# A change to a kernel

A Trainium2 kernel in raw Bass. Each change is traced through the code before it is run; then its result is given, and at the end why.

## The inputs

From the reference program:

~~~python
D_MODEL = 1024
BATCH = 1
SEQ = 512
DEPTH = 2
CHUNK = 64
Q_BLOCK = 128
N_A_LAYERS = DEPTH // 2
N_B_LAYERS = DEPTH - N_A_LAYERS
A_HEADS = 8
A_HEAD_DIM = D_MODEL // (2 * A_HEADS)
B_HEADS = 16
B_HEAD_DIM = D_MODEL // B_HEADS
LEFT_CHUNKS = 8
BAND_CHUNKS = LEFT_CHUNKS + 1
MAX_REL_DIST = 256
D_FF = -(-8 * D_MODEL // (3 * 256)) * 256
ROPE_THETA = 10000.0
LN_EPS = 1e-5
SUBLN_EPS = 1e-5
DEEPNORM_ALPHA = (2 * DEPTH) ** 0.25
DEEPNORM_BETA = (8 * DEPTH) ** -0.25
N_META = 16
EPS = 1e-6
HG_HEADS = 4
HG_DIM = 128
HG_WIDTH = HG_HEADS * HG_DIM
RET_HEADS = 4
RET_DK = 32
RET_DV = 64
RET_QK_WIDTH = RET_HEADS * RET_DK
RET_V_WIDTH = RET_HEADS * RET_DV
ROPE_BASE = 10000.0
LRU_WIDTH = 256
LRU_BLOCKS = 4
LRU_BLOCK = LRU_WIDTH // LRU_BLOCKS
LRU_CONV = 4
LRU_C = 8.0
D_MIX = HG_WIDTH + RET_V_WIDTH + LRU_WIDTH
IN_COLS = sum(IN_SIZES)
IN_SPLITS = tuple(int(s) for s in np.cumsum(IN_SIZES)[:-1])
D_FF_2 = 2816
FFN_CONV = 3
_drawn_inputs = setup_inputs
def setup_inputs(seed=0):
    out = dict(first_inputs(seed))
    for name, value in second_inputs(seed + 1).items():
        if name != "x":
            out[name + "_2"] = value
    return out
def setup_inputs(seed=0):
    import zlib
    import numpy as np
    out = dict(_drawn_inputs(seed))
    spreads = {}
    factors = {'a_subln_g': 4.776,
     'b_rel_bias': 4.545,
     'hg_lb_logits_2': 8.0,
     'hg_norm_g_2': 4.875,
     'ret_norm_g_2': 6.869,
     'lru_gate_a_b_2': 64.0,
     'lru_gate_i_b_2': 33.25,
     'norm_ffn_g_2': 2.955,
     'ffn_conv_b_2': 5.587,
     'final_norm_g_2': 8.014,
     'lru_conv_b_2': 5.985}
    for name, (base, spread) in spreads.items():
        noise = np.random.default_rng([zlib.crc32(name.encode()), seed]).standard_normal(out[name].shape)
        drawn = base * np.exp(spread * noise) if base else spread * noise
        out[name] = __import__('jax').numpy.asarray(drawn.astype(out[name].dtype))
    for name, factor in factors.items():
        out[name] = (out[name] * factor).astype(out[name].dtype)
    return out
~~~

## The kernel

This version passes the check below. Parts that the changes do not touch are left out, as marked.

~~~python
import math
from contextlib import ExitStack
import numpy as np
import concourse.bass as bass
from concourse import mybir
D = 1024
T = 528
META = 16
FF = 2816
NF = FF // 128
ALPHA = 4.0 ** 0.25
RAW = 2
# ... lines 13 to 19 left out
def mixer_column(name):
    base = {"hq": 0, "hf": 512, "v": 1024, "hg": 1536, "rq": 2048, "rk": 2176, "rv": 2304, "rg": 2560, "lx": 2816, "ly": 3072}
# ... lines 22 to 26 left out
    u, at = 3, 0
# ... lines 28 to 91 left out
    at, n = {}, 0
# ... lines 93 to 95 left out
        at[name] = n
        n += k
    return at, n
CI, CM, CG, CB, CPA, CPR, CE = 0, 128, 256, 384, 512, 640, 768
# ... lines 100 to 111 left out
        self.engine, self.n, self.passed = engine, 0, {}
    def wait_ge(self, sem, value):
        if self.passed.get(id(sem), 0) < value:
            self.engine.wait_ge(sem, value)
            self.passed[id(sem)] = value
    def up(self, *event):
        self.n += 1
        if self.counts.counted:
            assert self.counts.value[event] == (self.sem, self.n), event
        else:
            assert event not in self.counts.value, event
            self.counts.value[event] = (self.sem, self.n)
        return self.sem, 1
# ... lines 125 to 145 left out
        self.at = 0
# ... lines 147 to 154 left out
        for _ in range(n):
            self.slot()
    def finish(self):
        for w in self.works:
            for _ in w[0]:
                pass
# ... lines 161 to 166 stand in the diff
    a = 1024 * p + 248
    return [(a, 0, 264), (a + 264, 264, T)]
def rope_slots(g):
    return (15, 23, 31, 39) if g else (30, 32, 34, 39)
def attention_steps(g):
    return 34 if g == 3 else 48
# ... lines 173 to 180 left out
HV = [(META, 264), (264, T)]
def tokens(s):
    first = (META - 2 if s == 6 else META) if s >= 6 else 0
    return [(first, 264), (264, T)]
# ... lines 185 to 191 left out
def in_bank(b, c0, c1):
    return 512 * b + c0 - META, c0, c1
NAT = [(META + 128 * i, META + 128 * i + 128) for i in range(4)]
NAT5 = [(0, META)] + NAT
def build(nc, wts, xT, mT, pp, cst, cstm, tA, tR, causal, biasT, gates, out, spill):
    F = mybir.dt.float32
# ... lines 198 to 206 left out
    with ctx:
# ... lines 208 to 211 left out
        X = sb("X", [128, 8, T])
        XH = sb("XH", [128, 8, T], R)
        XL = sb("XL", [128, 8, T], R)
# ... lines 215 to 218 left out
        C = sb("C", [128, CN])
        rstd = sb("rstd", [128, T])
# ... lines 221 to 223 left out
        TM = sb("tmp", [128, 4, T])
        tmp = [TM[:, i, :] for i in range(4)]
        P = ctx.enter_context(nc.psum_tensor("P", [128, 4096], F))
# ... lines 227 to 247 left out
        SQ = sb("SQ", [128, 6, T], F, ph)
        ph.close()
        GHH = sb("GHH", [128, NF, T], R, ph)
        GHL = sb("GHL", [128, NF, T], R, ph)
        ph.close()
        GH = sb("GH", [128, 8, T], R, ph)
        GL = sb("GL", [128, 8, T], R, ph)
        VI = sb("VI", [128, 5, 512], F, ph)
        VR = sb("VR", [128, 5, 256], F, ph)
        maskw = sb("masks", [128, 216], mybir.dt.int32, ph)
        rmask = sb("rmask", [128, 128], F, ph)
        tab = sb("tab", [128, 4, T], F, ph)
        gw = sb("gw", [128, 4, 128], F, ph)
        hA, hB, hK = (sb(n, [128, T], F, ph) for n in ("hA", "hB", "hK"))
        Qs, Gs, QAs, KBs = ([sb(f"{n}{i}", [128, T], F, ph) for i in range(2)] for n in ("hQ", "hG", "hQA", "hKB"))
        KT = sb("KT", [128, 512], F, ph)
        S = sb("S", [128, 4, 128], F, ph)
        SC = sb("SC", [128, 512], F, ph)
        SD = sb("SD", [128, 144], F, ph)
# ... lines 267 to 270 left out
        masks = maskw[:, :].bitcast(U8).rearrange("p (l c) -> p l c", l=6)
        scd = SC[:, :].rearrange("p (j c) -> p j c", c=128)
        Xf = X[:, :, :].rearrange("p k t -> p (k t)")
        LX = [Xf[:, (T + 3) * n:(T + 3) * (n + 1)] for n in range(2)]
        la, li = (X[:, 3, :], X[:, 5, :]), (X[:, 4, :], tmp[3])
        lth = [LX[n][:, 0:T] for n in range(2)]
# ... lines 277 to 281 left out
        pe_done, act_done, dve_done, pool_done = (semaphore(n + "_done") for n in ("pe", "act", "dve", "pool"))
# ... lines 283 to 291 left out
        at = Counts()
        pe, act, dve, pool, sp = (Line(at, s) for s in (pe_done, act_done, dve_done, pool_done, None))
        ident = C[:, CI:CI + 128]
# ... lines 295 to 302 left out
        C1 = slice(META, T)
# ... lines 304 to 307 left out
        def bank(b, n=512):
            return P[:, 512 * b:512 * b + n]
        def pair_bank(p):
            return P[:, 1024 * p + 248:1024 * p + 248 + T]
# ... lines 312 to 327 left out
        def half(src, sz, c0):
            return src[:, c0:T].rearrange("p (n h s) -> p n h s", h=2, s=sz)
        def sp_program(nc, e):
# ... lines 331 to 353 left out
            for hf, (a, b) in enumerate(HV):
                for m in range(0, 8, 2):
                    sp.wait_ge(*at("final", m + 1, hf))
                    nc.sync.dma_start(out[:, m:m + 2, a - META:b - META], X[:, m:m + 2, a:b]).then_inc(out_stored[m % 4 // 2], 16)
            for i in range(2):
                sp.wait_ge(out_stored[i], 64)
        def pool_program(nc, e):
# ... lines 361 to 370 left out
            nc.gpsimd.dma_start(X[:, :, 0:META], mT).then_inc(meta_loaded, 16)
# ... lines 372 to 382 left out
            for l in range(2):
# ... lines 384 to 400 left out
                pool.wait_ge(*at("ht", l, 0))
                nc.gpsimd.memset(hB[:, :], 1.0).then_inc(*pool.up("hB", l, 1))
                for h in range(2, 4):
                    pool.wait_ge(*at("ht", l, h - 1))
# ... lines 405 to 409 left out
        def pe_program(nc, e):
# ... lines 411 to 419 left out
            def part(u, k, segs, xh, xl, kx, c0, start, stop, loose=False):
                s = u % NS
                for i, (wb, xb) in enumerate(((WL, xh), (WH, xl), (WH, xh))):
                    for a, x0, x1 in segs:
                        ins = nc.tensor.matmul(P[:, a:a + x1 - x0], wb[:, s, 128 * k:128 * k + 128],
                                               xb[:, kx, x0 - c0:x1 - c0], start=start and i == 0, stop=stop and i == 2,
                                               skip_group_check=loose)
# ... lines 427 to 489 left out
            def wide_tokens(u, p, event, slot):
                pe.wait_ge(*at("wlo", u))
                for j, (b, tiles) in enumerate(((2 * p, NAT[0:2]), (2 * (1 - p), [(0, META)]), (2 * p + 1, NAT[2:4]))):
                    take(b)
                    for k in range(8):
                        if k == 4:
                            pe.wait_ge(*at("wlo", u + 1))
                        for n, (c0, c1) in enumerate(tiles):
                            o = P[0:c1 - c0, 512 * b + 256 * n:512 * b + 256 * n + 256]
                            for i, (xb, wb) in enumerate(((XL, WH), (XH, WL), (XH, WH))):
                                ins = nc.tensor.matmul(o, xb[:, k, c0:c1], wb[:, (u + k // 4) % NS, 256 * (k % 4):256 * (k % 4) + 256],
                                                       start=n == 0 and k == 0 and i == 0, stop=k == 7 and i == 2,
                                                       skip_group_check=True)
# ... lines 503 to 509 left out
            def values_of(layer, g, u, slot):
                pe.wait_ge(*at("wlo", u))
                pe.wait_ge(*at("wlo", u + 1))
                for b in range(2):
                    take(b)
                    for k in range(8):
                        for n in range(2):
                            c0, c1 = NAT[2 * b + n]
                            o = P[:, 512 * b + 256 * n:512 * b + 256 * n + 256]
                            for i, (xb, wb) in enumerate(((XL, WH), (XH, WL), (XH, WH))):
                                ins = nc.tensor.matmul(o, xb[:, k, c0:c1], wb[:, (u + k // 4) % NS, 256 * (k % 4):256 * (k % 4) + 256],
                                                       start=n == 0 and k == 0 and i == 0, stop=k == 7 and i == 2,
                                                       skip_group_check=True)
# ... lines 523 to 618 left out
            def layer_norm(s, tiles, us, xh, xl, c0):
# ... lines 620 to 646 left out
                def beside(m, kt):
                    if last == 2:
                        if m == 6 and kt == 3:
                            mean(0)
                        elif m == 7 and kt == 2:
                            var(0, *range(8))
                    elif kt == 3:
                        mean(0)
                    elif kt == 11:
# ... lines 656 to 676 left out
                def between(phase, k):
                    if s == 3:
                        if phase == 0 and k in (1, 2):
                            var(1, 2 * k + 2, 2 * k + 3)
                        elif phase == 1 and k % 4 == 3:
                            sums(1, *range(k - 3, k + 1))
                    elif phase == 0:
                        if k == 2:
                            mean(1)
                        elif k >= 4:
# ... lines 687 to 693 left out
            def out_and_norm(s, u, work, oh, ol, ev):
                more = 0 if s else 2
                out_first(u, work, oh, ol, range(6), [one(n) for n in range(more)] + [one(ln_bank(s, i)) for i in range(3)], (ev,), META, s, more)
                def tiles(i, r):
                    if i < 3:
                        finish_tile(u + more + i, r, oh, ol, (6, 7), (ev,), META)
                    elif i < 3 + more:
                        pe.wait_ge(*at("wlo", u + 2 + i))
                        for k in range(2):
                            ins = part(u + 2 + i, k, r, oh, ol, 6 + k, META, k == 0, k == 1)
                        ins.then_inc(*pe.up("unit", u + 2 + i))
                    else:
                        tile(u + more + i, r, oh, ol, c0=META)
                return layer_norm(s, tiles, ((u + more + 6,), (u + more + 7,)), oh, ol, META)
# ... lines 708 to 718 left out
            def feed_forward(l, between):
# ... lines 720 to 729 left out
                return layer_norm(1 + 2 * l, lambda m, r: down(UD, m, r, HH, HL, "hl", l, META), (range(UD + 21, UD + 24),), HH, HL, META)
# ... lines 731 to 820 left out
                        take(b)
                        half_tile(s, m, hf, us[m - 8 + last], pair_of(m % 3, s)[hf], xh, xl, 0, beside if hf and m == 8 - last else None)
                        give((b,), ("res", s, m, hf))
                def between(phase, k):
                    if phase == 0 and k == 3:
                        sums(1)
                return between if s < 7 else sums(1)
# ... lines 828 to 850 stand in the diff
                    c, o = META + 128 * j, 2048 + 128 * j
                    nc.tensor.matmul(P[0:64, o + 64:o + 128], KBs[0][:, c:c + 64], QAs[0][:, c + 64:c + 128],
                                     start=(j == 0), stop=False, skip_group_check=True)
                for j in range(4):
                    for b in (0, 64):
                        c, o = META + 128 * j + b, 2048 + 128 * j + b
                        ins = nc.tensor.matmul(P[b:b + 32, o + 32:o + 64], KBs[1][:, c:c + 32], QAs[1][:, c + 32:c + 64],
# ... lines 858 to 871 stand in the diff
                take(4)
                v = slice(128 * h, 128 * h + 128)
                nc.tensor.matmul(P[:, 2048:2176], KT[0:16, 384:512], VI[0:16, 0, v], start=True, stop=False, skip_group_check=True)
                for j in range(3):
                    ins = nc.tensor.matmul(P[:, 2176 + 128 * j:2304 + 128 * j], KT[:, 128 * j:128 * j + 128], VI[:, 1 + j, v],
                                           start=False, stop=(j == 2), skip_group_check=True)
                ins.then_inc(*pe.up("hkv", l, h))
# ... lines 879 to 881 left out
                pe.wait_ge(*at("hsc", l, h))
                pe.wait_ge(*at("hd1", l, h, 7))
                take(6, 7)
                o = 1024 * 3 + 248
                nc.tensor.matmul(P[:, o:o + META], VI[0:16, 0, v], SD[0:16, 128:144], start=True, stop=False, skip_group_check=True)
                for j in range(4):
                    c0 = META + 128 * j
# ... lines 889 to 895 stand in the diff
                yield
                pe.wait_ge(*at("hsq", l, h))
                take(4, 5)
                ones_sum(ones_head, tmp[2], two(2), True, True).then_inc(*pe.up("hms", l, h))
                give((4, 5), ("hln", l, h))
                for _ in range(5):
                    yield
# ... lines 903 to 920 left out
            def ret_scores(l):
# ... lines 922 to 928 left out
                for n in range(2):
# ... lines 930 to 935 left out
                    for j in range(4):
                        c = META + 128 * j
                        for hf in range(2):
                            rows = slice(64 * n + 32 * hf, 64 * n + 32 * hf + 32)
                            o = 512 * (6 + hf) + 128 * j
                            ins = nc.tensor.matmul(P[:, o:o + 128], RK[rows, c:c + 128], RQ[rows, c:c + 128],
                                                   start=(j == 0), stop=(j == 3), skip_group_check=True)
# ... lines 943 to 947 left out
                nc.tensor.transpose(P[0:16, 2944:3072], RK[:, 0:16], ident)
                for j in range(3):
                    ins = nc.tensor.transpose(P[:, 2560 + 128 * j:2688 + 128 * j], RK[:, META + 128 * j:META + 128 * j + 128], ident)
# ... lines 951 to 953 left out
            def ret_values(l):
                pe.wait_ge(*at("rkt", l))
                pe.wait_ge(*at("rv", l, 2))
                for i in range(2):
                    take(5)
                    for j in (2 * i, 2 * i + 1):
                        o = 2560 + 256 * (j % 2)
                        k, v = (KTr[:, 128 * j - 128:128 * j], VR[:, j, :]) if j else (KTr[0:16, 384:512], VR[0:16, 0, :])
                        ins = nc.tensor.matmul(P[:, o:o + 256], k, v, start=(j % 2 == 0), stop=(j % 2 == 1), skip_group_check=True)
# ... lines 963 to 966 left out
                for n in range(2):
# ... lines 968 to 971 left out
                    for hf in range(2):
                        hh, s0 = 2 * n + hf, 64 * hf
                        nc.tensor.matmul(P[s0:s0 + 64, o:o + META], VR[:, 0, 64 * hh:64 * hh + 64], SMr[:, hh, :],
                                         start=True, stop=False, skip_group_check=True)
                    for j in range(4):
                        c0 = META + 128 * j
                        for a, b in segments(c0, c0 + 128):
                            for hf in range(2):
                                hh, s0 = 2 * n + hf, 64 * hf
                                nc.tensor.matmul(P[s0:s0 + 64, o + a:o + b], VR[:, 1 + j, 64 * hh:64 * hh + 64],
                                                 SCr[:, hh, a - META:b - META], start=(a == 264), stop=False, skip_group_check=True)
                            for hf in range(2):
                                hh, s0 = 2 * n + hf, 64 * hf
                                rows = slice(32 * hh, 32 * hh + 32)
                                ins = nc.tensor.matmul(P[s0:s0 + 64, o + a:o + b], Sr[rows, j, 64 * hh:64 * hh + 64], RQ[rows, a:b],
                                                       start=False, stop=True, skip_group_check=True)
# ... lines 988 to 1007 left out
            def mixer(l, between):
# ... lines 1009 to 1011 left out
                for n, name in enumerate(("hf", "hq", "hg")):
# ... lines 1013 to 1055 left out
        def act_program(nc, e):
            act.begin(e)
            done = [0]
            def high_half(a):
                nc.scalar.activation(WH[:, 0, a:a + 512], raw[:, 0, a:a + 512], ACT.Copy).then_inc(*act.up(*(("whi", 0) if a else ("whi0",))))
            def highs(upto):
                while done[0] <= min(upto, NU - 1):
# ... lines 1063 to 1068 left out
                    nc.scalar.activation(WH[:, u % NS, 0:length(u)], raw[:, u // 2 % RAW, a:a + length(u)], ACT.Copy
                                         ).then_inc(*act.up("whi", u))
            def pair_a(p):
                for n in range(10):
                    i, lane = n // 2, n % 2
                    b0, ke = 2 + 2 * lane, 128 * (n // 2 + 1)
                    if n < 8:
# ... lines 1076 to 1079 left out
                        elif p:
# ... lines 1081 to 1086 left out
                    if n >= 2:
# ... lines 1088 to 1091 left out
                        nc.scalar.activation(turned(aTs[lane], i),
                                             bank(6, 128 * i + 128).rearrange("p (j c) -> p j c", c=128), ACT.Copy
# ... lines 1094 to 1107 left out
                for lane in range(2):
                    act.wait_ge(*at("anorm", p, lane))
                    nc.scalar.activation(OH[:, 2 * p + lane, :], tmp[lane][:, 0:512], ACT.Copy).then_inc(*act.up("oh", 2 * p + lane))
                    yield
            def layer_a():
# ... lines 1113 to 1116 left out
                def high_part(g, k):
                    for n, at_k in enumerate(rope_slots(g)):
                        if k == at_k + 1:
# ... lines 1120 to 1122 left out
                            nc.scalar.activation(AH[g % 2][:, n, :], rope_buffers(g, n)[0], ACT.Copy).then_inc(*act.up("ah", g, n))
                for g in range(4):
                    work = Weave(48, (pair_a(g - 1), 26)) if g else Weave(48)
                    for n in range(4):
# ... lines 1127 to 1135 left out
                        nc.scalar.activation(rope_buffers(g, n)[0], bank(bank_a(g, n)), ACT.Copy, scale=0.125 if n < 2 else 1.0
# ... lines 1137 to 1141 left out
                    for b in range(2):
# ... lines 1143 to 1146 left out
                        for n in (2 * b, 2 * b + 1):
                            nc.scalar.activation(VN[:, n, vc:vc + 256], v_psum(n), ACT.Copy).then_inc(*act.up("v", 0, g, n))
                    highs(U + 6 * g + 5 + NS)
                    work.finish()
            def layer_norm(s, ver, units, last):
# ... lines 1152 to 1162 left out
                def root(hf):
                    a, b = HV[hf]
                    act.wait_ge(*at("var", s, 7, hf))
                    nc.scalar.activation(rstd[:, a:b], bank(var_bank(hf))[:, a - META:b - META], ACT.Ln, bias=eps5).then_inc(*act.up("ln", s, hf))
# ... lines 1167 to 1177 left out
                if s == 3:
# ... lines 1179 to 1185 left out
                    for m in range(8):
# ... lines 1187 to 1190 left out
                        elif m == 3:
                            highs(top + 3)
                        elif m == 4:
# ... lines 1194 to 1200 left out
                for m in range(8):
# ... lines 1202 to 1204 left out
                    elif m == 3:
                        highs(top + 4 - last)
                    elif m >= 5:
# ... lines 1208 to 1228 left out
            def feed(s, m, hf):
                a, b = tokens(s)[hf]
                act.wait_ge(*at("rnm", s, m, hf))
                nc.scalar.activation(XH[:, m, a:b], tmp[m % 4][:, a:b], ACT.Copy).then_inc(*act.up("xh", s + 1, m, hf))
            def feed_forward(l):
                U = first[f"f{l}"]
                for n in range(2 * NF):
# ... lines 1236 to 1238 left out
                    elif n == 0:
# ... lines 1240 to 1246 left out
                    if n % 2:
                        act.wait_ge(*at("mul", l, m))
                        nc.scalar.activation(HH[:, m, :], tmp[m % 4][:, 0:512], ACT.Copy).then_inc(*act.up("hh", l, m))
# ... lines 1250 to 1257 left out
            def group_b(g):
                for n in range(10):
# ... lines 1260 to 1269 left out
                    for hf in range(2):
                        if n >= 2:
# ... lines 1272 to 1275 left out
                            nc.scalar.activation(turned(aTB[lane][hf], i),
                                                 bank(bank_t(g, hf), 128 * i + 128).rearrange("p (j c) -> p j c", c=128), ACT.Copy
                                                 ).then_inc(*act.up("bT", g, n - 2, hf))
                    yield
                for lane in range(2):
                    act.wait_ge(*at("bpv", g, lane))
                    nc.scalar.activation(OH2[:, 2 * g + lane, :], bank(3 + 2 * lane), ACT.Copy).then_inc(*act.up("oh2", 2 * g + lane))
                    yield
            def layer_b():
# ... lines 1285 to 1287 left out
                for g in range(4):
                    for n in range(4):
# ... lines 1290 to 1296 left out
                        nc.scalar.activation(BH[g % 2][:, n, :], bank(bank_a(g, n)), ACT.Copy, scale=0.125 if n < 2 else 1.0
# ... lines 1298 to 1304 left out
                    for b in range(2):
                        work.slots(8)
                        act.wait_ge(*(at("unit", U + 6 * g + 5) if b else at("vhalf", 1, g)))
                        for n in (2 * b, 2 * b + 1):
                            nc.scalar.activation(VB[:, n, vc:vc + 256], v_psum(n), ACT.Copy).then_inc(*act.up("v", 1, g, n))
# ... lines 1310 to 1318 left out
            def residual(s, units, last):
# ... lines 1320 to 1347 left out
                for m in range(8):
# ... lines 1349 to 1353 left out
                    elif m == 4:
# ... lines 1355 to 1358 left out
            def hgrn(l, h):
                for _ in range(7):
                    yield
                act.wait_ge(*at("hc", l, h, 4))
                if h:
                    act.wait_ge(*at("hpv", l, h - 1))
                else:
                    act.wait_ge(*at("hz1", l))
# ... lines 1367 to 1383 stand in the diff
                if h:
                    act.wait_ge(*at("gl", l, h - 1))
                nc.scalar.activation(tmp[2], pair_bank(3), ACT.Square).then_inc(*act.up("hsq", l, h))
                nc.scalar.activation(QAs[0][:, :], pair_bank(3), ACT.Copy).then_inc(*act.up("ho", l, h))
                yield
                act.wait_ge(*at("hms", l, h))
                nc.scalar.preload_act_table_set("natural_log_exp_and_others")
# ... lines 1391 to 1397 left out
                nc.scalar.activation(GH[:, h, :], tmp[2], ACT.Copy).then_inc(*act.up("gh", l, h))
# ... lines 1399 to 1424 left out
            def lru_gate(l):
                for n in range(2):
                    act.wait_ge(*at("la7", l, n))
                    nc.scalar.activation(GH[:, 6 + n, :], hseq[n], ACT.Copy).then_inc(*act.up("gh", l, 6 + n))
                    yield
                yield
            def ret_scores(l):
# ... lines 1432 to 1434 left out
                nc.scalar.activation(KTr[:, 0:384], P[:, 2560:2944], ACT.Copy).then_inc(*act.up("rkt0", l))
                nc.scalar.activation(KTr[0:16, 384:512], P[0:16, 2944:3072], ACT.Copy).then_inc(*act.up("rkt", l))
                yield
            def ret_values(l):
                yield
                yield
                for n in range(2):
                    act.wait_ge(*at("rpv", l, n))
                    nc.scalar.activation(ro[n], pair_bank(3), ACT.Copy).then_inc(*act.up("ro", l, n))
# ... lines 1444 to 1454 left out
            def ret_gate(l):
                for n in range(2):
                    act.wait_ge(*at("rgm", l, n))
                    nc.scalar.activation(GH[:, 4 + n, :], ro[n], ACT.Copy).then_inc(*act.up("gh", l, 4 + n))
                    yield
                yield
            def mixer(l):
                U = first[f"m{l}"]
                def hf(u, p, h):
                    act.wait_ge(*at("unit", u))
                    if h:
                        act.wait_ge(*at("hp", l, h - 1, -1))
                    nc.scalar.activation(tmp[0], pair_bank(p), ACT.Sigmoid).then_inc(*act.up("hf0", l, h))
                    nc.scalar.activation(tmp[1], pair_bank(p), ACT.Sigmoid, scale=-1.0).then_inc(*act.up("hf", l, h))
# ... lines 1469 to 1475 stand in the diff
                    if h >= 2:
                        act.wait_ge(*at("hn2", l, h - 2))
                    nc.scalar.activation(Gs[h % 2][:, :], pair_bank(p), ACT.Silu).then_inc(*act.up("hg", l, h))
                def lx(u, p, n):
                    act.wait_ge(*at("unit", u))
                    act.wait_ge(spilled, 16 * (l + 1))
                    act.wait_ge(*at("lx0", l, n))
                    nc.scalar.activation(LX[n][:, 3:T + 3], pair_bank(p), ACT.Copy).then_inc(*act.up("lx", l, n))
                def raw_head(name):
                    def evict(u, p, n):
                        act.wait_ge(*at("unit", u))
                        act.wait_ge(*at("la5", l, 1))
                        nc.scalar.activation(rraw[n], pair_bank(p), ACT.Copy).then_inc(*act.up(name, l, n))
# ... lines 1489 to 1493 left out
                def ly(u, p, n):
                    act.wait_ge(*at("unit", u))
                    act.wait_ge(*at("hp", l, 3, -1))
                    nc.scalar.activation(tmp[n], pair_bank(p), ACT.Gelu_apprx_tanh).then_inc(*act.up("ly", l, n))
                def wide(name, u, p, slots):
                    dst, c = {"v0": (VI, 0), "v1": (VI, 256), "rv": (VR, 0)}[name]
                    for j, (b, n) in enumerate(((2 * p, 1), (2 * (1 - p), 0), (2 * p + 1, 3))):
                        works.slots(4 if j == 1 else 8)
                        act.wait_ge(*(at("unit", u + 1) if j == 2 else at(name, l, "part", j)))
                        if j == 1:
                            act.wait_ge(*at("vr0", l))
                            nc.scalar.activation(dst[0:META, 0, c:c + 256], P[0:META, 512 * b:512 * b + 256], ACT.Copy
                                                 ).then_inc(*act.up(name, l, j))
                        else:
                            nc.scalar.activation(dst[:, n:n + 2, c:c + 256], bank(b).rearrange("p (n c) -> p n c", c=256), ACT.Copy
                                                 ).then_inc(*act.up(name, l, j))
                evicts = {"hf": hf, "hq": hq, "hg": hg, "lx": lx, "rq": raw_head("rq"), "rk": raw_head("rk"), "rg": rg, "ly": ly}
                for n, evict in enumerate((hf, hq, hg)):
# ... lines 1512 to 1527 left out
            def conv_glu(l):
                U = first[f"g{l}"]
                a0, a1 = tokens(4 + 2 * l)[0][0], tokens(5 + 2 * l)[0][0]
                for n in range(2 * NF):
# ... lines 1532 to 1546 left out
                    else:
                        act.wait_ge(*at("gmul", l, m))
                        nc.scalar.activation(GHH[:, m, a1:], tmp[2 * m % 4][:, a1:], ACT.Copy).then_inc(*act.up("ghh", l, m))
# ... lines 1550 to 1558 left out
            for k in range(8):
                act.wait_ge(x_loaded[k], 16)
                nc.scalar.activation(XH[:, k, C1], X[:, k, C1], ACT.Copy).then_inc(*act.up("xh", 0, k))
# ... lines 1562 to 1579 left out
        def dve_program(nc, e):
# ... lines 1581 to 1641 left out
            def layer_a():
# ... lines 1643 to 1656 left out
                for g in range(4):
                    work = Weave(48, (pair_a(g - 1), 26)) if g else Weave(48)
                    for k in range(0 if g else 24, 48):
# ... lines 1660 to 1662 left out
                        for n, at_k in enumerate(rope_slots(g)):
                            if k == at_k:
                                rotate(g, n)
                            elif k == at_k + 3:
# ... lines 1667 to 1669 left out
            def layer_norm(s, ver, tiles, last):
                order = tile_order(s)
                for i, us in enumerate(tiles[:8 - last]):
# ... lines 1673 to 1683 left out
                    elif s in (0, 2):
# ... lines 1685 to 1702 left out
                def res(m, hf):
                    a, b = HV[hf]
                    x, pb = X[:, m, a:b], bank(HALF_BANK[m, hf])[:, a - META:b - META]
# ... lines 1706 to 1715 left out
                def centre(hf, *ms):
                    a, b = HV[hf]
                    pb = bank(mean_bank(s, hf))[:, a - META:b - META]
# ... lines 1719 to 1764 left out
                for m in range(10):
# ... lines 1766 to 1773 left out
                    elif 5 <= m < 9:
# ... lines 1775 to 1864 left out
            def group_b(g):
                def biased(n):
# ... lines 1867 to 1869 left out
                    both = X[:, k:k + 2, META:META + ke]
                    dve.wait_ge(*at("bs", g, n))
                    for hf in range(2):
# ... lines 1873 to 1876 left out
                        elif g:
# ... lines 1878 to 1907 left out
            def layer_b():
# ... lines 1909 to 1918 left out
                for g in range(4):
                    work = Threads((group_b(g), 33, 3, attention_steps(g)))
                    for k in range(attention_steps(g)):
# ... lines 1922 to 1924 left out
                        elif k == 4:
                            lows(U + 6 * g + 3 + NS)
                        elif g == 3 and k == 18:
                            lows(U + 23 + NS)
                        elif g < 3 and k > 16:
                            if k % 8 == 1 and k > 17:
                                low_part(g + 1, k // 8 - 3)
                            elif k % 8 == 2:
# ... lines 1933 to 1943 left out
            def output_tail(U, work):
                for k in range(30):
# ... lines 1946 to 1948 left out
                    elif k in (8, 14):
# ... lines 1950 to 1984 left out
            def hgrn(l, h):
                lbv = lbvs[l]
                Q, K, A, B = Qs[h % 2], hK, hA, hB
                def prep(lev):
                    b, sz, c0 = lev % 2, 1 << lev, 0 if lev < 4 else META
                    qa, kb = QAs[b], KBs[b]
                    Av, Bv, Qv, Kv, QAv, KBv = (half(x, sz, c0) for x in (A, B, Q, K, qa, kb))
                    if lev == 0:
                        dve.wait_ge(*at("hq", l, h))
                        dve.wait_ge(*at("hB", l, h))
                        dve.wait_ge(*at("hp", l, h, -1))
                        if h:
                            dve.wait_ge(*at("hn1", l, h - 1))
                    if lev >= 2:
                        dve.wait_ge(*at("hs", l, h, lev - 2))
                    if lev:
                        dve.wait_ge(*at("hA", l, h, lev - 1))
                    if lev < 2 and h == 0:
                        nc.vector.tensor_tensor(qa[:, :], Q[:, :], A[:, :], ALU.mult).then_inc(*dve.up("hd1" if lev else "hp", l, h, lev))
                    else:
                        nc.vector.tensor_tensor(QAv[:, :, 1, :], Qv[:, :, 1, :], Av[:, :, 1, :], ALU.mult
                                                ).then_inc(*dve.up("hd1" if lev else "hp", l, h, lev))
                    if h == 0 and 0 < lev < 3:
                        nc.vector.tensor_tensor(kb[:, :], K[:, :], B[:, :], ALU.mult).then_inc(*dve.up("hp", l, h, lev))
                    elif lev:
                        nc.vector.tensor_tensor(KBv[:, :, 0, :], Kv[:, :, 0, :], Bv[:, :, 0, :], ALU.mult).then_inc(*dve.up("hp", l, h, lev))
                    nb = (T - c0) // (2 * sz)
                    ea = Av[:, :, 1, sz - 1:sz].broadcast_to([128, nb, sz])
                    dve.wait_ge(*at("hp", l, h, lev))
                    nc.vector.tensor_tensor(Bv[:, :, 0, :], Bv[:, :, 0, :], ea, ALU.mult).then_inc(*dve.up("hBl", l, h, lev))
                    eb = Av[:, :, 0, sz - 1:sz].broadcast_to([128, nb, sz])
                    dve.wait_ge(*at("hBl", l, h, lev))
# ... lines 2017 to 2023 stand in the diff
                    dve.wait_ge(*at("hst", l, h - 1, 3))
                nc.vector.tensor_scalar(A[:, :], tmp[0], lbv[:, 4 + h:5 + h], lbv[:, h:h + 1], ALU.mult, ALU.add
                                        ).then_inc(*dve.up("hz", l, h))
                nc.vector.tensor_scalar(K[:, :], tmp[1], lbv[:, 4 + h:5 + h], float(128 ** -0.5), ALU.mult, ALU.mult
                                        ).then_inc(*dve.up("hp", l, h, -1))
# ... lines 2029 to 2038 stand in the diff
                            dve.wait_ge(mask_loaded, 16 * (l + 1))
# ... lines 2040 to 2055 stand in the diff
                if h:
                    dve.wait_ge(*at("hpv", l, h - 1))
                nc.vector.tensor_scalar(S[:, 0, :], bank(4, 128), 1.0, None, ALU.mult).then_inc(*dve.up("hst", l, h, 0))
                for j in range(1, 4):
                    dve.wait_ge(*at("hst", l, h, j - 1))
                    nc.vector.scalar_tensor_tensor(S[:, j, :], S[:, j - 1, :], A[:, META + 128 * j - 1:META + 128 * j],
                                                   P[:, 2048 + 128 * j:2176 + 128 * j], ALU.mult, ALU.add
# ... lines 2063 to 2068 left out
                nc.vector.scalar_tensor_tensor(tmp[2], QAs[0][:, :], par("hgn", l), tmp[2], ALU.mult, ALU.mult
# ... lines 2070 to 2078 left out
            def lru(l):
                def conv(n):
# ... lines 2081 to 2085 left out
                    nc.vector.tensor_scalar(y, x[:, 3:T + 3], cw(3), par("lcb", 2 * l + n), ALU.mult, ALU.add).then_inc(*dve.up("lc", l, n, 0))
                    for j in range(3):
                        dve.wait_ge(*at("lc", l, n, j))
                        nc.vector.scalar_tensor_tensor(y, x[:, j:j + T], cw(j), y, ALU.mult, ALU.add
# ... lines 2090 to 2215 left out
            def conv_glu(l):
                U = first[f"g{l}"]
                a0, a1 = tokens(4 + 2 * l)[0][0], tokens(5 + 2 * l)[0][0]
                for n in range(2 * NF):
# ... lines 2220 to 2228 left out
                    nc.vector.scalar_tensor_tensor(y[:, a0 + 1:T], p[:, a0:T - 1], w(1), y[:, a0 + 1:T], ALU.mult, ALU.add).then_inc(*dve.up("conv1", l, n))
                    dve.wait_ge(*at("conv1", l, n))
                    nc.vector.scalar_tensor_tensor(y[:, a0 + 2:T], p[:, a0:T - 2], w(0), y[:, a0 + 2:T], ALU.mult, ALU.add).then_inc(*dve.up("conv", l, n))
# ... lines 2232 to 2270 left out
        at.counted = True
# ... lines 2272 to 2287 left out
def constants():
# ... lines 2289 to 2303 left out
    for lev in range(-1, 5):
        b = 1 << max(lev, 0)
        on = s == t if lev < 0 else (s < t) & (s // (2 * b) == t // (2 * b)) & (s // b != t // b)
        blk = on[0:32, 0:32]
        m[:, lev + 1, 0:128] = np.tile(blk, (4, 4))
        if lev < 4:
            m[0:16, lev + 1, 128:144] = blk[0:16, 0:16]
    inv = (f(10000.0) ** (-np.arange(0, 64, 2, dtype=f) / f(64))).astype(f)
    ang = np.arange(512, dtype=f)[:, None] * inv[None, :]
    co, si = np.cos(ang).T, np.sin(ang).T
    ta = np.stack([np.concatenate([co] * 4), np.concatenate([-si, si, -si, si])], 1).astype(f)
    th = (f(10000.0) ** (-np.linspace(0.0, 1.0, 16, dtype=f))).astype(f)
    ang = np.arange(T, dtype=f)[:, None] * th[None, :]
    co, si = np.cos(ang).T, np.sin(ang).T
    h = np.arange(4, dtype=np.float64)
    lg = np.repeat(np.log1p(-np.exp2(-5.0 - h)), 32)[:, None] * np.arange(T)
# ... lines 2320 to 2332 left out
def pack_params(p):
    at, n = param_columns()
# ... lines 2335 to 2337 left out
    def tiles(a):
        return a.reshape(-1, 128).T
# ... lines 2340 to 2348 left out
    put("retn", np.concatenate([p["ret_norm_g_2"]] * 2, 1).T)
# ... lines 2350 to 2357 left out
def kernel(**inputs):
# ... lines 2359 to 2366 left out
    c, masks, ta, tr, causal = constants()
# ... lines 2368 to 2392 left out
~~~

## The check

Each version is built for the chip and then run in the instruction-level simulator with its race detector on. The run must end, and the outputs must be finite and agree with the reference within bounds. A version can fail by a data race, a semaphore race, a deadlock, NaN or inf, wrong values, a read of memory that it has not written, or a refusal by the build. The simulator fills memory that was never written with NaN and refuses most reads of bytes that still belong to an earlier tile.

## Change 1, to the kernel above

~~~diff
--- before.py
+++ after.py
@@ -161,6 +161,8 @@
 def mixer_threads(hgrn, lru, ret_scores, ret_values, lru_gate, ret_gate):
     return Threads((lru(), 10, 30, 94), (hgrn(0), 16, 1, 57), (hgrn(1), 16, 54, 102), (hgrn(2), 16, 98, 146), (hgrn(3), 16, 145, 193),
                    (ret_scores(), 6, 112, 142), (ret_values(), 8, 157, 185), (ret_gate(), 3, 182, 197), (lru_gate(), 3, 188, 206))
+def level_area(lev):
+    return 2192 if lev == 0 else 2048
 def one(b):
     return [(512 * b, META, T)]
 def two(p):
@@ -828,23 +830,26 @@
             def hgrn(l, h):
                 Q = Qs[h % 2]
                 yield
-                for lev in range(-1, 5):
-                    b = lev % 2
-                    qa, kb = (Q, hK) if lev < 0 else (QAs[b], hK if lev == 0 else KBs[b])
-                    pe.wait_ge(*at("hp", l, h, lev))
-                    pe.wait_ge(*at("hq", l, h))
+                for levels in ((-1, 0), (1,), (2,), (3,), (4,)):
                     take(4)
-                    for j in range(4):
-                        for r in range(0, 128, 32):
-                            c, o = META + 128 * j + r, 2048 + 32 * j
-                            ins = nc.tensor.matmul(P[r:r + 32, o:o + 32], kb[:, c:c + 32], qa[:, c:c + 32],
-                                                   start=(j == 0), stop=(j == 3), skip_group_check=True)
-                    if lev < 4:
-                        ins = nc.tensor.matmul(P[0:16, 2176:2192], kb[:, 0:16], qa[:, 0:16], start=False, stop=True,
-                                               skip_group_check=True)
-                    ins.then_inc(*pe.up("hs", l, h, lev))
+                    for lev in levels:
+                        qa, kb = (Q, hK) if lev < 0 else (QAs[lev % 2], hK if lev == 0 else KBs[lev % 2])
+                        area = level_area(lev)
+                        pe.wait_ge(*at("hp", l, h, lev))
+                        pe.wait_ge(*at("hq", l, h))
+                        for j in range(4):
+                            for r in range(0, 128, 32):
+                                c, o = META + 128 * j + r, area + 32 * j
+                                ins = nc.tensor.matmul(P[r:r + 32, o:o + 32], kb[:, c:c + 32], qa[:, c:c + 32],
+                                                       start=(j == 0 and lev != 0), stop=(j == 3), skip_group_check=True)
+                        if lev < 4:
+                            ins = nc.tensor.matmul(P[0:16, area + 128:area + 144], kb[:, 0:16], qa[:, 0:16], start=False, stop=True,
+                                                   skip_group_check=True)
+                        ins.then_inc(*pe.up("hs", l, h, lev))
                     give((4,), ("hc", l, h, lev))
                     yield
+                    if lev == 0:
+                        yield
                 pe.wait_ge(*at("hp", l, h, 6))
                 take(4)
                 for j in range(4):
@@ -858,14 +863,14 @@
                                                start=(j == 0 and b == 64), stop=(j == 3), skip_group_check=True)
                 ins.then_inc(*pe.up("hs", l, h, 6))
                 give((4,), ("hsc", l, h))
-                yield
                 pe.wait_ge(*at("hp", l, h, 7))
                 take(5)
-                nc.tensor.transpose(P[0:16, 2944:3072], KBs[1][:, 0:16], ident)
+                nc.tensor.transpose(P[0:16, 2944:3072], hK[:, 0:16], ident)
                 for j in range(3):
-                    ins = nc.tensor.transpose(P[:, 2560 + 128 * j:2688 + 128 * j], KBs[1][:, META + 128 * j:META + 128 * j + 128], ident)
+                    ins = nc.tensor.transpose(P[:, 2560 + 128 * j:2688 + 128 * j], hK[:, META + 128 * j:META + 128 * j + 128], ident)
                 ins.then_inc(*pe.up("ht", l, h))
                 give((5,), ("hkt", l, h))
+                yield
                 yield
                 pe.wait_ge(*at("hkt", l, h))
                 pe.wait_ge(*at(f"v{h // 2}", l, 2))
@@ -889,7 +894,7 @@
                     for a, b in segments(c0, c0 + 128):
                         nc.tensor.matmul(P[:, o + a:o + b], VI[:, 1 + j, v], SC[:, a - META:b - META],
                                          start=(a == 264), stop=False, skip_group_check=True)
-                        ins = nc.tensor.matmul(P[:, o + a:o + b], S[:, j, :], QAs[1][:, a:b], start=False, stop=True,
+                        ins = nc.tensor.matmul(P[:, o + a:o + b], S[:, j, :], Q[:, a:b], start=False, stop=True,
                                                skip_group_check=True)
                 ins.then_inc(*pe.up("hpv", l, h))
                 give((6, 7), ("ho", l, h))
@@ -1367,17 +1372,17 @@
                 for r in range(0, 128, 32):
                     nc.scalar.activation(scd[r:r + 32, :, r:r + 32], SD[r:r + 32, 0:128].rearrange("p (j c) -> p j c", c=32), ACT.Copy
                                          ).then_inc(*act.up("hsd", l, h, r))
+                act.wait_ge(*at("ht", l, h))
+                if h:
+                    act.wait_ge(*at("hkv", l, h - 1))
+                nc.scalar.activation(KT[:, 0:384], P[:, 2560:2944], ACT.Copy).then_inc(*act.up("hkt0", l, h))
+                nc.scalar.activation(KT[0:16, 384:512], P[0:16, 2944:3072], ACT.Copy).then_inc(*act.up("hkt", l, h))
                 act.wait_ge(*at("hs", l, h, 6))
                 pb = bank(4).rearrange("p (j c) -> p j c", c=128)
                 for i, (r0, r1, c) in enumerate(((0, 32, 32), (64, 96, 96), (0, 64, 64))):
                     nc.scalar.activation(scd[r0:r1, :, c:c + r1 - r0], pb[r0:r1, :, c:c + r1 - r0], ACT.Copy
                                          ).then_inc(*act.up(*(("hsc", l, h) if i == 2 else ("hs6", l, h, i))))
                 yield
-                act.wait_ge(*at("ht", l, h))
-                if h:
-                    act.wait_ge(*at("hkv", l, h - 1))
-                nc.scalar.activation(KT[:, 0:384], P[:, 2560:2944], ACT.Copy).then_inc(*act.up("hkt0", l, h))
-                nc.scalar.activation(KT[0:16, 384:512], P[0:16, 2944:3072], ACT.Copy).then_inc(*act.up("hkt", l, h))
                 yield
                 yield
                 act.wait_ge(*at("hpv", l, h))
@@ -1469,7 +1474,7 @@
                 def hq(u, p, h):
                     act.wait_ge(*at("unit", u))
                     if h >= 2:
-                        act.wait_ge(*at("hp", l, h - 2, 7))
+                        act.wait_ge(*at("hpv", l, h - 2))
                     nc.scalar.activation(Qs[h % 2][:, :], pair_bank(p), ACT.Silu).then_inc(*act.up("hq", l, h))
                 def hg(u, p, h):
                     act.wait_ge(*at("unit", u))
@@ -2017,7 +2022,8 @@
                     nc.vector.tensor_tensor(Av[:, :, 1, :], Av[:, :, 1, :], eb, ALU.mult).then_inc(*dve.up("hA", l, h, lev))
                 def merge(lev):
                     n = 144 if lev < 4 else 128
-                    nc.vector.copy_predicated(SD[:, 0:n], masks[:, lev + 1, 0:n], P[:, 2048:2048 + n]).then_inc(*dve.up("hc", l, h, lev))
+                    a = level_area(lev)
+                    nc.vector.copy_predicated(SD[:, 0:n], masks[:, lev + 1, 0:n], P[:, a:a + n]).then_inc(*dve.up("hc", l, h, lev))
                 dve.wait_ge(*at("hf", l, h))
                 dve.wait_ge(*at("lb", l))
                 if h:
@@ -2029,10 +2035,14 @@
                 dve.wait_ge(*at("hz", l, h))
                 prep(0)
                 yield
-                for lev in range(-1, 5):
-                    dve.wait_ge(*at("hs", l, h, lev))
-                    if lev == -1:
-                        if h:
+                prep(1)
+                yield
+                for levels in ((-1, 0), (1,), (2,), (3,), (4,)):
+                    for lev in levels:
+                        dve.wait_ge(*at("hs", l, h, max(lev, 0)))
+                        if lev >= 0:
+                            dve.wait_ge(*at("hc", l, h, lev - 1))
+                        elif h:
                             dve.wait_ge(*at("hpv", l, h - 1))
                             dve.wait_ge(*at("hsd", l, h - 1, 96))
                         else:
@@ -2040,16 +2050,15 @@
                             nc.vector.memset(SC[:, :], 0.0).then_inc(*dve.up("hz1", l))
                             nc.vector.memset(SD[:, :], 0.0).then_inc(*dve.up("hz2", l))
                             dve.wait_ge(*at("hz2", l))
-                    else:
-                        dve.wait_ge(*at("hc", l, h, lev - 1))
-                    merge(lev)
+                        merge(lev)
                     prep(lev + 2)
-                    yield
-                dve.wait_ge(*at("hs", l, h, 6))
+                    if lev < 4:
+                        yield
                 dve.wait_ge(*at("hA", l, h, 6))
-                nc.vector.tensor_tensor(KBs[1][:, 0:META + 384], K[:, 0:META + 384], B[:, 0:META + 384], ALU.mult
+                nc.vector.tensor_tensor(K[:, 0:META + 384], K[:, 0:META + 384], B[:, 0:META + 384], ALU.mult
                                         ).then_inc(*dve.up("hp", l, h, 7))
-                nc.vector.tensor_tensor(QAs[1][:, META:T], Q[:, META:T], A[:, META:T], ALU.mult).then_inc(*dve.up("hd1", l, h, 7))
+                nc.vector.tensor_tensor(Q[:, META:T], Q[:, META:T], A[:, META:T], ALU.mult).then_inc(*dve.up("hd1", l, h, 7))
+                yield
                 yield
                 yield
                 dve.wait_ge(*at("hkv", l, h))
~~~

### Trace

1. The hunks, in order.
- `level_area(lev)`: PSUM column 2192 for level 0, 2048 otherwise, both in bank 4.
- PE `hgrn` loop: levels -1 and 0 share one `take(4)`/`give`; level 0 loses `start`; one extra `yield`.
- PE tail: one `yield` moves from before the transposes to after them; the transposes read `hK` instead of `KBs[1]`.
- PE `hpv` matmul reads `Q` instead of `QAs[1]`.
- ACT `hgrn`: the `KT` copies from bank 5 move ahead of the `hs 6` copies.
- ACT `hq` waits on `hpv` of h-2 instead of `hp 7`.
- DVE `merge` reads `level_area(lev)`.
- DVE loop: `prep(1)` moves ahead; merges -1 and 0 are grouped; the wait on `hs 6` is removed; the last products go in place into `K` and `Q`.

2. Does level 0 fit bank 4? Level -1 covers 2048..2192 and level 0 covers 2192..2336, with its meta block at 2320..2336. Bank 4 ends at 2560, so the areas are disjoint and inside it.

3. Does level 0 without `start` add onto stale data? The Trainium skill, "PSUM — Partial Sum Buffer", states that a first matmul clears the written-bits of the whole bank on the quadrants it writes, and that a later matmul overwrites where the bit is clear. Level -1, j=0, starts with r=0, 32, 64, 96, so all four quadrants are cleared. Level 0's columns are then written once each, including `P[0:16, 2320:2336]`. The page warns that bits are set per quadrant and column; no column of a quadrant is written twice here. `merge(0)` reads rows 16..127 of the meta columns only under a mask that is zero there, and `pair_bank(2)` (2296..2824) has covered those columns in earlier units.

4. Bank conflict between merge and PE? `merge(-1)` waits on `hs max(-1,0)` = `hs 0`, which follows both levels. The next `take(4)` follows `give((4,), ("hc", l, h, 0))`, and `merge(0)` waits on `hc -1`, so `hc 0` covers both reads. The body of `take` is left out.

5. Prep calls: 0, 1, then `prep(lev + 2)` with lev = 0..4, giving 2..6, the same set as before. `prep(1)` writes `QAs[1]` and `KBs[1]`. For h>0 their last readers are now the previous head's level-5 matmuls, before `hs 6`. `prep(0)` waits on `hn1` of h-1, after the PE's `hms`; lines around the one that raises it are left out. That wait stands ahead of `prep(1)` on the same queue.

6. The in-place write of `K`. `K` is `hK`. PE reads `hK` at levels -1 and 0, and the DVE has waited on `hs 0` and later. DVE readers are `prep(1..6)`, each followed by `dve.wait_ge(*at("hp", l, h, lev))`, and `hA 6` comes after them. The removed wait on `hs 6` protected `KBs[1]` and `QAs[1]`, which this pair no longer writes. Values are unchanged, since `prep(6)` has read `K` and `Q` before they are scaled.

7. The in-place write of `Q[:, META:T]`. PE reads `Q` at level -1 (`hs -1`, covered by `hs 0`). The `hpv` matmul reads it after `pe.wait_ge(*at("hd1", l, h, 7))`. The segments start at `c0 = META + 128 * j`, all inside the scaled range. The next ACT write of `Qs[h % 2]` now waits on `hpv` of h-2, the last reader. For h<2 of the next layer the final residual chain lies between. This access closes.

8. New reader of `hK`: the transposes, event `ht h`. The next writer is head h+1's `tensor_scalar(K[:, :], tmp[1], ...)` raising `hp -1`. What orders it after `ht h`? Printed waits ahead of it: `hf`, `lb`, and `dve.wait_ge(*at("hst", l, h - 1, 3))` under `if h`. `hst 0` follows `dve.wait_ge(*at("hkv", l, h))`; the PE's `hkv` follows `hkt`, which waits on `ht`. The Trainium skill, "PSUM — Partial Sum Buffer", gives matmuls completing in program order, so `hkv` lies after the transposes as well. The write-after-read closes at the `hst` wait.

9. `KT` moved earlier. It still waits on `ht h` and on `hkv` of h-1, the last reader of `KT`. ACT reads bank 5 there and bank 4 next; PE's next `take(5)` follows `give((5,), hkt)`, and `take(4)` for `hkv` follows `give((4,), hsc)`. PE wrote bank 4 (`hs 6`) before `ht`, so no overlap arises.

10. Yield counts. PE: before, 1 + 6 + 1 + 1 up to `hkv`; now 1 + 5 + 1 + 0 + 2, also 9. DVE: before, 1 + 6 + 2 = 9; now 1 + 1 + 4 + 3 = 9. ACT keeps three yields after the copies. The PE and DVE totals match the 16 of `Threads`.

11. Cycles inside one head, by step. PE step 1 needs `hp -1`, `hp 0` (DVE step 0). DVE step 1 `prep(1)` needs only `hA 0`. DVE step 2 needs `hs 0` (PE step 1). PE step 3, level 1, needs `hc 0` (DVE step 2). Levels 2, 3, 4 at PE steps 4, 5, 6 need `hc` 1, 2, 3 from DVE steps 3, 4, 5, and DVE step 3 needs `hs 1` from PE step 3, as in the same-step pattern of producer first. DVE step 6 needs `hs 4` (PE step 6), runs `prep(6)`, which needs `hs 4`, then raises `hp 7`. PE step 7 needs `hp 6`, `hc 4`, `hp 7`, all DVE step 6. ACT step 7 needs `hc 4` and `ht` (PE step 7). Every wait points to the same or an earlier step.

12. Cycles across threads. `take(5)` moves from PE step 8 to 7; bank 5 is shared with `ret_scores` (112..142), `ret_values` (157..185), `hms` and `pair_bank(2)`. Step 7 of head 2 lies near slot 98 + 7·3 = 119, of head 3 near 166. The release it needs comes from earlier-slot work on ACT or DVE; the placement inside `Threads` is left out. The ACT `hq` wait is later than before: `hq 2` now needs `hpv 0`, about step 10 of head 0, slot 1 + 10·3.5 = 36. `hq 2` must come after `hp 7` of head 0, formerly step 7, and `hg 2` waits on the still later `hn2` of h-2. The slot of the `hq` unit (lines 1512 to 1527) is left out.

13. Semaphores and operands. Every event name is raised once per (l, h); `hc -1` is still raised and is awaited by `merge(0)`. `hK` and `Q` are fp32 SBUF tiles of the same shape as those replaced; `merge` has one PSUM input. No space grows.

14. Weighing. No printed line gives a race, a stale read or a wrong value. The riskiest new access is the next head's write of `hK` against the transposes, closed by `dve.wait_ge(*at("hst", l, h - 1, 3))`. The open risk is a deadlock through the later `hq` wait or the earlier `take(5)`, which depends on omitted slot placement. The version should pass.

Verdict before the run: it passes the check (chance of passing: 77 in 100).

### Result

The version passed the check. It also gave the right result on a Trainium2 chip.

## Why change 1 passed

A near version failed with a data race:

~~~text
PsumBankConflict: PSUM bank conflict (core 0): DVE READ(P) and the earlier PE WRITE(P) both use PSUM bank 4, partitions 0-31, and nothing orders them: the earlier instruction is PE instruction #6657 and engine DVE is only synchronized with PE instructions through #6640.
Prior Instruction I-15154 :  PE Matmult out=[dt.float32@P_set+2320:[[4096, 16], [1, 16]]] in=[dt.float32@hQA0_set:[[528, 128], [1, 16]], dt.float32@hK_set:[[528, 128], [1, 16]]] start_tensor_calc=False stop_tensor_calc=True tile_size=(128, 32) tile_position=(0, 0)  update:S[pe_done]++1
[cut]
~~~

From that version to this one:

~~~diff
--- before.py
+++ after.py
@@ -2040,5 +2040,5 @@
                 for levels in ((-1, 0), (1,), (2,), (3,), (4,)):
                     for lev in levels:
-                        dve.wait_ge(*at("hs", l, h, lev))
+                        dve.wait_ge(*at("hs", l, h, max(lev, 0)))
                         if lev >= 0:
                             dve.wait_ge(*at("hc", l, h, lev - 1))
~~~

The change puts levels -1 and 0 under one `take(4)`: level -1 writes PSUM columns 2048..2192 and level 0 writes 2192..2336, both inside bank 4 (2048..2560). The columns are disjoint, but the deciding rule is per bank and quadrant. The Trainium skill, "PSUM — Partial Sum Buffer", states that two engines on one bank and quadrant collide even at different addresses, and the message applies the same rule. No `take` stands between the two levels on the PE, so only a DVE wait keeps `merge(-1)` away from the level-0 matmuls. That wait is `dve.wait_ge(*at("hs", l, h, max(lev, 0)))`: for lev = -1 it waits for `hs 0`, raised by the last matmul of the group.

The near version waited on `("hs", l, h, lev)`, so only on `hs -1`. Its message names `I-15154`, level 0's meta matmul at column 2320 (2192 + 128) with `hQA0` and `hK`, as PE #6657, with the DVE synchronized through #6640. The gap of 17 matches level 0's 16 + 1 matmuls. The message is cut before the DVE read, but `merge(-1)` is the only DVE read of PSUM between the waits on `hs -1` and `hs 0`, and its wait is the only one that the differing line alters. Before the change, `give((4,), ("hc", l, h, lev))` after every level held the next level back. The near version on a chip: not run.

The trace in hindsight. Step 4 decided it: `merge(-1)` waits on `hs 0`, the very line the near version lacked, though the step did not state the bank rule. The last step named the `hK` write as riskiest instead.

Step 3 is not shown by the printed lines in "only under a mask that is zero there": `np.tile(blk, (4, 4))` goes to `0:128`, rows 16..127 of columns 128..144 are set in left-out lines, so their value was assumed.

Steps 4, 5, 7 and 12 rested on left-out lines (`take`, `hn1`, the residual chain, `Threads`). The pass settles the deadlock doubt over the `hq` wait and `take(5)`.

To carry over. When two matmul groups are packed into one PSUM bank under a single take and give, check that the reader of the first group waits for the last matmul of the whole pack, since disjoint columns in the same bank and quadrant still collide.
